# A change to a kernel

A Trainium2 kernel in Tile. Each change is traced through the code before it is run; then its result is given, and at the end why.

## The inputs

From the reference program:

~~~python
D_MODEL = 2048
BATCH = 1
SEQ = 256
DEPTH = 1
MIX_WIDTH = D_MODEL
ATTN_WIDTH = MIX_WIDTH // 2
SSM_WIDTH = MIX_WIDTH - ATTN_WIDTH
HEAD_DIM = 64
N_Q_HEADS = ATTN_WIDTH // HEAD_DIM
KV_RATIO = 8
N_KV_HEADS = N_Q_HEADS // KV_RATIO
KV_DIM = N_KV_HEADS * HEAD_DIM
WINDOW = 128
SSM_GROUP = 16
N_SSM_GROUPS = SSM_WIDTH // SSM_GROUP
STATE = 64
IN_COLS = ATTN_WIDTH + 2 * KV_DIM + SSM_WIDTH
D_FF = ((8 * D_MODEL // 3 + 255) // 256) * 256
CONV_WIDTH = 3
EPS = 1e-6
NEG = -1e30
kernel_name = "hybrid_swa_s5_convffn_sandwich_adaln"
_drawn_inputs = setup_inputs
def setup_inputs(seed: int = 0) -> dict:
    key = jax.random.key(seed)
    ks = jax.random.split(key, 32)
    nrm = jax.random.normal
    G, P, H = N_SSM_GROUPS, STATE, SSM_GROUP
    return {
        "x": nrm(ks[0], (BATCH, SEQ, D_MODEL), jnp.float32),
        "c": nrm(ks[1], (BATCH, D_MODEL), jnp.float32),
        "w_ada": nrm(ks[2], (DEPTH, D_MODEL, 6 * D_MODEL), jnp.float32) * (0.5 * D_MODEL ** -0.5),
        "b_ada": nrm(ks[3], (DEPTH, 6 * D_MODEL), jnp.float32) * 0.02,
        "g_pre_mix": 1.0 + 0.1 * nrm(ks[4], (DEPTH, D_MODEL), jnp.float32),
        "g_post_mix": 1.0 + 0.1 * nrm(ks[5], (DEPTH, D_MODEL), jnp.float32),
        "w_in": nrm(ks[6], (DEPTH, D_MODEL, IN_COLS), jnp.float32) * D_MODEL ** -0.5,
        "attn_sinks": nrm(ks[7], (DEPTH, N_Q_HEADS), jnp.float32),
        "lam_re": -0.5 + 0.01 * nrm(ks[8], (DEPTH, G, P), jnp.float32),
        "lam_im": jnp.pi * jnp.arange(P, dtype=jnp.float32)[None, None, :]
                  + 0.01 * nrm(ks[9], (DEPTH, G, P), jnp.float32),
        "log_step": jax.random.uniform(ks[10], (DEPTH, G), jnp.float32,
                                       minval=math.log(1e-3), maxval=math.log(1e-1)),
        "ssm_b_re": nrm(ks[11], (DEPTH, G, P, H), jnp.float32) * (2 * H) ** -0.5,
        "ssm_b_im": nrm(ks[12], (DEPTH, G, P, H), jnp.float32) * (2 * H) ** -0.5,
        "ssm_c_re": nrm(ks[13], (DEPTH, G, H, P), jnp.float32) * 0.5,
        "ssm_c_im": nrm(ks[14], (DEPTH, G, H, P), jnp.float32) * 0.5,
        "ssm_d": nrm(ks[15], (DEPTH, G, H), jnp.float32),
        "w_glu": nrm(ks[16], (DEPTH, SSM_WIDTH, SSM_WIDTH), jnp.float32) * SSM_WIDTH ** -0.5,
        "g_attn_out": 1.0 + 0.1 * nrm(ks[17], (DEPTH, ATTN_WIDTH), jnp.float32),
        "g_ssm_out": 1.0 + 0.1 * nrm(ks[18], (DEPTH, SSM_WIDTH), jnp.float32),
        "w_out": nrm(ks[19], (DEPTH, MIX_WIDTH, D_MODEL), jnp.float32) * MIX_WIDTH ** -0.5,
        "g_pre_ffn": 1.0 + 0.1 * nrm(ks[20], (DEPTH, D_MODEL), jnp.float32),
        "g_post_ffn": 1.0 + 0.1 * nrm(ks[21], (DEPTH, D_MODEL), jnp.float32),
        "w_up": nrm(ks[22], (DEPTH, D_MODEL, 2 * D_FF), jnp.float32) * D_MODEL ** -0.5,
        "conv_w": nrm(ks[23], (DEPTH, CONV_WIDTH, 2 * D_FF), jnp.float32) * CONV_WIDTH ** -0.5,
        "conv_b": nrm(ks[24], (DEPTH, 2 * D_FF), jnp.float32) * 0.01,
        "w_down": nrm(ks[25], (DEPTH, D_FF, D_MODEL), jnp.float32) * D_FF ** -0.5,
    }
def setup_inputs(seed=0):
    import zlib
    import numpy as np
    out = dict(_drawn_inputs(seed))
    spreads = {}
    factors = {'attn_sinks': 3.227, 'lam_re': 8.0, 'conv_b': 7.389}
    for name, (base, spread) in spreads.items():
        noise = np.random.default_rng([zlib.crc32(name.encode()), seed]).standard_normal(out[name].shape)
        drawn = base * np.exp(spread * noise) if base else spread * noise
        out[name] = __import__('jax').numpy.asarray(drawn.astype(out[name].dtype))
    for name, factor in factors.items():
        out[name] = (out[name] * factor).astype(out[name].dtype)
    return out
~~~

## The kernel

This version passes the check below. Parts that the changes do not touch are left out, as marked.

~~~python
import math
from contextlib import ExitStack
import concourse.bass as bass
import concourse.tile as tile
from concourse import mybir
from concourse._compat import with_exitstack
F32 = mybir.dt.float32
F32R = mybir.dt.float32r
AF = mybir.ActivationFunctionType
ALU = mybir.AluOpType
AX = mybir.AxisListType
PSUM = bass.MemoryType.PSUM
DRAM = bass.MemoryType.DRAM
P = 128
D = 2048
KD = D // P
S = 256
FF = 5632
KF = FF // P
HD = 64
T = 8
NC = S // T
NQ = 32
SH = 16
EPS = 1e-6
NEG = -1e30
LATE = 11
MAGIC = 12582912.0
TWO_PI = 2.0 * math.pi
# ... lines 30 to 32 left out
SH_M, SC_M, GT_M, SH_F, SC_F, GT_F = range(6)
# ... lines 34 to 39 left out
C1W = _off
def dap(ap, offset, dims):
    return bass.AP(tensor=ap.tensor, offset=ap.offset + offset, ap=[list(d) for d in dims])
@with_exitstack
def decoder_layer(ctx: ExitStack, tc: tile.TileContext, i, out):
    nc = tc.nc
    ctx.enter_context(tc.manual_schedule(engines={mybir.EngineType.SP}))
    V, A, G, PE = nc.vector, nc.scalar, nc.gpsimd, nc.tensor
    const = ctx.enter_context(tc.tile_pool(name="const", bufs=1, reuse_waits="tile"))
    rawp = ctx.enter_context(tc.tile_pool(name="rawp", bufs=5, reuse_waits="tile"))
    keep = ctx.enter_context(tc.tile_pool(name="keep", bufs=1, reuse_waits="tile"))
    dram = ctx.enter_context(tc.tile_pool(name="dram", bufs=1, space=DRAM))
    psum = ctx.enter_context(tc.tile_pool(name="psum", bufs=1, space=PSUM))
    def bank(b, name):
        return psum.tile([P, 512], F32, tag=f"b{b}", name=name)
    cnt = [0]
    def raw(src, cols, name, q=None):
        cnt[0] += 1
        t = rawp.tile([P, 2048], F32, tag="raw", name=f"{name}_{cnt[0]}")
        (q or nc.sync).dma_start(t[:, :cols], src)
        return t
    c1 = const.tile([P, C1W], F32, name="c1")
    nc.sync.dma_start(c1, i["consts"])
    def col(name):
        o_, w_ = C1[name]
        return c1[:, o_:o_ + w_]
    ident = col("ident")
    x1 = keep.tile([P, 2, D], F32, tag="x", name="x1")
    for tt in range(2):
        nc.sync.dma_start(x1[:, tt], i["x"][:, tt])
    stat = const.tile([P, 64], F32, name="stat")
    neg_half = const.tile([P, 2], F32, name="neg_half")
    V.memset(neg_half, -0.5)
    ones = const.tile([P, 32], F32, name="ones")
    V.memset(ones, 1.0)
    e_col = const.tile([P, NQ], F32, name="e_col")
    V.memset(e_col, math.e)
    csil = const.tile([P, KD], F32, name="csil")
# ... lines 78 to 82 left out
    s0.enter_context(tc.manual_schedule(engines={mybir.EngineType.Pool}))
    cpad = const.tile([P, KD, 32], F32, name="cpad")
    G.memset(cpad, 0.0)
    G.tensor_copy(cpad[:, :, 0], csil)
    cbc = keep.tile([P, D], F32, tag="cbc", name="cbc")
    def bcast_rows(src_cols, dst, b0):
        for n4 in range(4):
            ps = bank(b0 + n4 % 2, "ps_bc")
            for j in range(4):
                k = 4 * n4 + j
                PE.matmul(ps[:, j * P:(j + 1) * P], lhsT=src_cols[:, k:k + 1].to_broadcast([P, P]), rhs=ident,
                          start=True, stop=True)
            A.copy(dst[:, n4 * 512:(n4 + 1) * 512], ps)
    bcast_rows(csil, cbc, 6)
    ada = const.tile([P, 6 * KD], F32, name="ada")
    def ada_granule(vec, m, cbc=cbc):
        return ada_sum(vec, m, raw(i["w_ada"][vec, m], 2048, f"ada{vec}"), cbc)
    def ada_sum(vec, m, t, cbc=cbc):
        return V.tensor_tensor_reduce(t, t, cbc, 1.0, 0.0, ALU.mult, ALU.add,
                                      accum_out=ada[:, vec * KD + m:vec * KD + m + 1])
    def acol(vec, m):
        return ada[:, vec * KD + m:vec * KD + m + 1]
    bp1 = const.tile([P, 6 * KD], F32, name="bp1")
    V.tensor_scalar_add(bp1, col("bT"), 1.0)
    shift = const.tile([P, 2, KD], F32, name="shift")
    scale = const.tile([P, 2, KD], F32, name="scale")
    def scale_col(which, vec, g, m):
        V.tensor_scalar(scale[:, which, m:m + 1], acol(vec, m), bp1[:, vec * KD + m:vec * KD + m + 1],
                        col(g)[:, m:m + 1], ALU.add, ALU.mult)
    def shift_col(which, vec, m):
        V.tensor_add(shift[:, which, m:m + 1], acol(vec, m), col("bT")[:, vec * KD + m:vec * KD + m + 1])
    def rstd_of(dst, sums, width, n):
        V.tensor_scalar(dst, sums, 1.0 / n, EPS, ALU.mult, ALU.add)
        G.tensor_tensor(dst, dst, neg_half[:, :width], ALU.pow)
    def act_scale(dst, src, s_):
        A.activation(dst, src, AF.Copy, scale=s_)
    act = ctx.enter_context(tc.tile_pool(name="act", bufs=1, reuse_waits="tile"))
    s1 = ExitStack()
    p1 = s1.enter_context(tc.tile_pool(name="p1", bufs=1, reuse_waits="tile"))
    p2 = s1.enter_context(tc.tile_pool(name="p2", bufs=1, reuse_waits="tile"))
    hT = [act.tile([P, 8, S], F32, tag=f"A{j}", name=f"hT{j}") for j in range(2)]
    xsq = p1.tile([P, 2, D], F32, tag="Z0", name="xsq")
    czd = p2.tile([P, 2048], F32, tag="X", name="czd")
    rbc = czd[:, 1664:1664 + S]
    for tt in range(2):
        V.tensor_tensor_reduce(xsq[:, tt], x1[:, tt], x1[:, tt], 1.0, 0.0, ALU.mult, ALU.add, accum_out=stat[:, tt:tt + 1])
    edt = const.tile([P, NQ], F32, name="edt")
    G.tensor_tensor(edt, e_col, col("log_step"), ALU.pow)
    rstd_of(stat[:, 2:4], stat[:, 0:2], 2, D)
    for tt in range(2):
        for k in range(0, KD, 4):
# ... lines 134 to 136 left out
            A.copy(hT[k // 8][:, k % 8:k % 8 + 4, tt * P:(tt + 1) * P], ps.rearrange("p (a b) -> p a b", a=4))
    def norm_rows(dst, r, ps):
        for tt in range(2):
            diag = xsq[:, 0, tt * P:(tt + 1) * P]
            V.tensor_scalar_mul(diag, ident, r[:, tt:tt + 1])
            PE.matmul(ps[:, tt * P:(tt + 1) * P], lhsT=ones[:, :1].to_broadcast([P, P]), rhs=diag, start=True, stop=True)
        A.copy(dst, ps[:, :S])
    norm_rows(rbc, stat[:, 2:4], bank(7, "ps_rn"))
    t1 = p1.tile([P, 4096], F32, tag="Z1", name="t1")
    t1o = [0]
    kdd = dram.tile([T, P, P], F32, name="kdd")
    def tmp1(*dims):
        n = math.prod(dims)
        t = t1[:, t1o[0]:t1o[0] + n]
        t1o[0] += n
        if len(dims) > 1:
            names = "abcd"[:len(dims)]
            t = t.rearrange(f"p ({' '.join(names)}) -> p {' '.join(names)}", **dict(zip(names, dims)))
        return t
    scA, shA, winA = {}, {}, {}
    def ld_ada(k):
        scA[k] = raw(i["w_ada"][SC_M, k], 2048, "scm")
        shA[k] = raw(i["w_sh"][k], 2048, "wsh")
    def ld_win(k):
        winA[k] = raw(i["w_in_a"][k], 1792, "win")
# ... lines 162 to 181 left out
    half_pi = const.tile([P, 1], F32, name="half_pi")
    V.memset(half_pi, math.pi / 2)
    A.activation(sn, rr, AF.Sin)
    A.activation(cs, ab, AF.Sin, scale=-1.0, bias=half_pi)
    pw = [const.tile([P, NQ, T + 1], F32, name=f"pw{r}") for r in range(3)]
# ... lines 187 to 223 left out
    bb = p1.tile([P, 2, NQ, SH], F32, tag="bb", name="bb")
# ... lines 225 to 233 left out
    QN = 4
    def cmul(dst, p_re, p_im, m_re, m_im, op, tmp, e=V):
        e.tensor_mul(dst, p_re, m_re)
        e.tensor_mul(tmp, p_im, m_im)
        e.tensor_tensor(dst, dst, tmp, op)
    def bp(t):
        return t.unsqueeze(3).to_broadcast([P, QN, T, SH])
    def bm(t):
        return t.unsqueeze(2).to_broadcast([P, QN, T, SH])
    W = p1.tile([P, NQ, 2, P], F32, tag="WM", name="W")
    tmp = tmp1(QN, T, SH)
    wts = {}
    def w_chunk(qc):
        qs = slice(qc * QN, (qc + 1) * QN)
        wt = wts[qc] = act.tile([P, 2, QN, T, SH], F32, tag=f"B{qc % 2}", name=f"wt{qc}")
        rr_, ri_ = rv[0][:, qs], rv[1][:, qs]
        br_, bi_ = bb[:, 0, qs], bb[:, 1, qs]
        cmul(wt[:, 0], bp(rr_), bp(ri_), bm(br_), bm(bi_), ALU.subtract, tmp)
        cmul(wt[:, 1], bp(rr_), bp(ri_), bm(bi_), bm(br_), ALU.add, tmp)
    def w_turn(qc, q2):
        wt = wts[qc]
        ps = bank(7, "ps_wt")
        for qq in range(2):
            for r in range(2):
                PE.transpose(ps[:, (qq * 2 + r) * P:(qq * 2 + r + 1) * P],
                             wt[:, r, q2 * 2 + qq].rearrange("p a b -> p (a b)"), ident)
        q = qc * QN + q2 * 2
        A.copy(W[:, q:q + 2].rearrange("p a b c -> p (a b c)"), ps)
    bd = p2.tile([P, 2, NQ, 2 * SH], F32, tag="V", name="bd")
    G.memset(bd, 0.0)
    dd = p2.tile([P, T, SH], F32, name="dd")
    G.dma_start(dd, i["d_diag"])
    mask = p2.tile([P, 3 * P], F32, name="mask")
# ... lines 267 to 271 left out
    Z = []
    def z_chunk(qc, e=V, ztmp=ztmp):
        if qc == 0:
            Z.extend(p1.tile([P, NQ, T, SH], F32, tag=f"Z{r}", name=f"Z{r}") for r in range(2))
        qs = slice(qc * QN, (qc + 1) * QN)
        pr, pi, pn = (pw[r][:, qs, :T] for r in range(3))
        cr_, ci_ = c_in[:, 0, qs], c_in[:, 1, qs]
        cmul(Z[0][:, qs], bp(pr), bp(pi), bm(cr_), bm(ci_), ALU.subtract, ztmp, e)
        cmul(Z[1][:, qs], bp(pn), bp(pr), bm(cr_), bm(ci_), ALU.subtract, ztmp, e)
    W_AT = (2, 3, 4, 5, 6, 7, 8, 9)
    Z_AT = (10, 11, 12, 13, 14, 15)
    accA = [bank(b, f"accA{b}") for b in range(7)]
    part = [const.tile([P, P], F32, name=f"part{r}") for r in range(2)]
    wb = {}
    def ld_winb(k4):
        wb[k4] = raw(i["w_in_b"][k4], 2048, "winb")
    def shift_rows(m):
        t = shA.pop(m)
        ps = bank(7, "ps_sh")
        for k in range(KD):
            j = k % 4
            PE.matmul(ps[32 * j:32 * j + 32, :P], lhsT=cpad[:, k], rhs=t[:, k * P:(k + 1) * P], start=(k < 4),
                      stop=(k >= KD - 4), tile_position=(0, 32 * j), skip_group_check=True)
        A.copy(part[m % 2], ps[:, :P])
        return ps
    def shift_sum(m, ps):
        PE.matmul(ps[:, P:P + 1], lhsT=part[m % 2], rhs=ones[:, :1], start=True, stop=True, skip_group_check=True)
        A.activation(shift[:, 0, m:m + 1], ps[:, P:P + 1], AF.Identity, bias=col("bT")[:, SH_M * KD + m:SH_M * KD + m + 1])
        hk = hT[m // 8][:, m % 8]
        A.activation(hk, hk, AF.Identity, bias=shift[:, 0, m:m + 1])
    def proj_a(k, cts):
        hk = hT[k // 8][:, k % 8]
        for ct in cts:
            PE.matmul(accA[ct // 2][:, (ct % 2) * S:(ct % 2 + 1) * S], lhsT=winA[k][:, ct * P:(ct + 1) * P], rhs=hk,
                      start=(k == 0 and ct % 2 == 0), stop=(k == KD - 1), skip_group_check=True)
    with tc.manual_schedule(engines={mybir.EngineType.PE}):
        for k in range(-1, KD):
# ... lines 309 to 342 left out
            if n == W_AT[-1] + 1:
                for g2 in range(2):
                    A.copy(bd[g2 * HD:(g2 + 1) * HD, :, :, g2 * SH:(g2 + 1) * SH], bb[g2 * HD:(g2 + 1) * HD])
                kd = p1.tile([P, T, P], F32, tag="bb", name="kd")
# ... lines 347 to 349 left out
            if n == KD - 1:
                ld_winb(0)
        sv.close()
    s1m = ExitStack()
    s1m.enter_context(tc.manual_schedule(engines={mybir.EngineType.PE, mybir.EngineType.DVE, mybir.EngineType.Activation}))
    late_ada = [(vec, m) for vec in (GT_M, SC_F) for m in range(KD)]
    ada_in = []
    def ld(n=1):
        for vec, m in late_ada[:n]:
            ada_in.append((vec, m, raw(i["w_ada"][vec, m], 2048, f"ada{vec}")))
        del late_ada[:n]
    def do(n=1):
        for _ in range(n):
            ada_sum(*ada_in.pop(0))
    def do_pool():
        vec, m, t = ada_in.pop(0)
        G.tensor_mul(t, t, cbc)
        ada_pool.append((vec, m, t))
    def do_act():
        vec, m, t = ada_pool.pop(0)
        A.activation(t, t, AF.Copy, accum_out=acol(vec, m))
    ada_pool = []
    accB = []
    def mm_winb(k4, kk):
        if k4 + kk == 0:
            accB.extend(bank(b, f"accB{b}") for b in (5, 6))
        wt = wb[k4]
        k = 4 * k4 + kk
        for ct in range(4):
            PE.matmul(accB[ct // 2][:, (ct % 2) * S:(ct % 2 + 1) * S], lhsT=wt[:, kk * 512 + ct * P:kk * 512 + (ct + 1) * P],
                      rhs=hT[k // 8][:, k % 8], start=(k == 0 and ct % 2 == 0), stop=(k == KD - 1), skip_group_check=True)
    uT = act.tile([P, 8, T, NC], F32, tag="B0", name="uT")
    ud = dram.tile([8, T, SH, 8, NC], F32, name="ud")
    U = act.tile([P, 64, NC], F32, tag="B1", name="U")
# ... lines 384 to 388 left out
    kT = p2.tile([P, S], F32, name="kT")
    vT = p2.tile([P, S], F32, name="vT")
    A.copy(kT, accA[4][:, :S])
    A.copy(vT, accA[4][:, S:])
    qT = p2.tile([P, 8, S], F32, tag="X", name="qT")
    def q_tiles(b, e):
        e(qT[:, 2 * b:2 * b + 2].rearrange("p a b -> p (a b)"), (accA[5], accA[6], *accB)[b])
# ... lines 396 to 402 left out
    vtok = p2.tile([P, 2, P], F32, name="vtok")
    def v_tok():
        ps = bank(4, "ps_vt")
        for tt in range(2):
            PE.transpose(ps[:, tt * P:(tt + 1) * P], vT[:, tt * P:(tt + 1) * P], ident)
        A.copy(vtok.rearrange("p a b -> p (a b)"), ps[:, :2 * P])
    def k_half(half):
        ps = bank((7, 0)[half], "ps_k")
# ... lines 411 to 421 left out
    Vs = []
    def vt(vb):
        return W[:, vb * 8:vb * 8 + 2].rearrange("p a b c -> p (a b) c")
    def v_bank(vb):
        ps = bank((2, 3, 4, 7)[vb], "ps_v")
        for b4 in range(4):
            for q4 in range(4):
                q, g2 = vb * 8 + (b4 // 2) * 4 + q4, b4 % 2
                PE.matmul(ps[32 * q4:32 * q4 + 32, b4 * P:(b4 + 1) * P], lhsT=U[:, 2 * q + g2],
                          rhs=W[:, q, :, g2 * HD:(g2 + 1) * HD], start=True, stop=True, tile_position=(0, 32 * q4),
                          skip_group_check=True)
        V.tensor_copy(vt(vb).rearrange("p (q r) (g s) -> p q r g s", q=2, g=2),
                      ps.rearrange("p (q g r s) -> p q r g s", q=2, g=2, r=2))
    def v_turn(vb):
        if vb == 0:
            Vs.append(p2.tile([P, NQ, 2, NC], F32, tag="V", name="Vs"))
        ps = bank((2, 3, 4, 7)[vb], "ps_vtr")
        for q2 in range(2):
            for r in range(2):
                PE.transpose(ps[:, (r * 2 + q2) * P:(r * 2 + q2 + 1) * P], vt(vb)[:, q2 * 2 + r], ident)
        A.copy(Vs[0][:, vb * 8:vb * 8 + 8].rearrange("p q r c -> p r q c"), ps.rearrange("p (r q c) -> p r q c", r=2, q=8))
    a8 = p2.tile([P, 2, NQ, 2], F32, name="a8")
    for r in range(2):
        G.tensor_copy(a8[:, 0, :, r], pw[0][:, :, T])
        G.tensor_copy(a8[:, 1, :, r], pw[2 - r][:, :, T])
    st1 = p2.tile([P, NQ, 2], F32, name="st1")
    st2 = p2.tile([P, NQ, 2], F32, name="st2")
    cur = [1]
    def scan(n):
        X = Vs[0]
        for c in range(cur[0], min(cur[0] + n, NC - 1)):
            V.tensor_mul(st1, X[:, :, :, c - 1], a8[:, 0])
            V.tensor_mul(st2, X[:, :, ::-1, c - 1], a8[:, 1])
            V.tensor_add(st1, st1, X[:, :, :, c])
            V.tensor_add(X[:, :, :, c], st1, st2)
        cur[0] += n
    X2 = []
    CH = NC // 2
    def x2_half(ch):
        if ch == 0:
            X2.extend(act.tile([P, NQ // 2, 2, 2, NC], F32, tag=t, name=f"X2{t}") for t in ("A0", "B0"))
            for half in range(2):
                G.memset(X2[half], 0.0)
        c0 = max(ch * CH, 1)
        for half in range(2):
            for g2 in range(2):
                rows = slice(g2 * HD, (g2 + 1) * HD)
                (V.tensor_copy if ch and g2 else A.copy)(
                    X2[half][rows, :, :, g2, c0:(ch + 1) * CH],
                    Vs[0][rows, half * 16:half * 16 + 16, :, c0 - 1:(ch + 1) * CH - 1])
    M = []
    def toeplitz():
        for ii in range(T):
            nc.sync.dma_start(M[0][ii * SH:(ii + 1) * SH, :, ii * SH:],
                              dap(kdd, 0, [[P, SH], [SH * P, 64], [1, P - ii * SH]]))
    def m_zero():
        M.append(p1.tile([P, 64, P], F32, tag="WM", name="M"))
        for n in range(4):
            G.memset(M[0][:, n * 16:n * 16 + 16], 0.0)
    ast = p2.tile([P, 8, 2, 8], F32, name="ast")
    pss, prob, pts = {}, {}, {}
    def att_scores(hp):
        pss[hp] = [bank(((0, 1), (5, 6))[hp > 3 and hp % 2][h2], "ps_s") for h2 in range(2)]
        for qs, ks, os_ in ((slice(0, P), slice(0, P), slice(0, P)), (slice(P, S), slice(0, S), slice(P, 3 * P))):
            for h2 in range(2):
                rows = slice(h2 * HD, (h2 + 1) * HD)
                PE.matmul(pss[hp][h2][:, os_], lhsT=qT[rows, hp, qs], rhs=kT[rows, ks], start=True, stop=True,
                          tile_position=(h2 * HD, 0), skip_group_check=True)
    def att_max(hp):
        if hp > 1 and hp % 3 == 2:
            s_ = prob[hp] = p1.tile([P, 2, 3 * P], F32, tag="bb", name="s_")
        else:
            s_ = prob[hp] = p2.tile([P, 2, 3 * P], F32, tag="s", name="s_", bufs=2)
        st = ast[:, hp]
        for h2 in range(2):
            sink = col("sinks")[:, hp + 8 * h2:hp + 8 * h2 + 1]
            for b, bs in ((0, slice(0, P)), (1, slice(P, 3 * P))):
                V.tensor_tensor_reduce(s_[:, h2, bs], pss[hp][h2][:, bs], mask[:, bs], HD ** -0.5, sink, ALU.add, ALU.max,
                                       accum_out=st[:, h2, 4 + b:5 + b])
        V.tensor_scalar_mul(st[:, :, 0:2], st[:, :, 4:6], -1.0)
        for h2 in range(2):
            for b, bs in ((0, slice(0, P)), (1, slice(P, 3 * P))):
                A.activation(s_[:, h2, bs], s_[:, h2, bs], AF.Exp, bias=st[:, h2, b:b + 1], accum_out=st[:, h2, 2 + b:3 + b])
            A.activation(st[:, h2, 4:6], st[:, h2, 0:2], AF.Exp, bias=col("sinks")[:, hp + 8 * h2:hp + 8 * h2 + 1])
    def att_norm(hp):
        st, s_ = ast[:, hp], prob[hp]
        V.tensor_add(st[:, :, 2:4], st[:, :, 2:4], st[:, :, 4:6])
        V.reciprocal(st[:, :, 2:4], st[:, :, 2:4])
        for h2 in range(2):
            for b, bs in ((0, slice(0, P)), (1, slice(P, 3 * P))):
                if hp > 3 or hp < 2:
                    V.tensor_scalar_mul(s_[:, h2, bs], s_[:, h2, bs], st[:, h2, 2 + b:3 + b])
                elif h2:
                    G.tensor_scalar_mul(s_[:, h2, bs], s_[:, h2, bs], st[:, h2, 2 + b:3 + b])
                else:
                    act_scale(s_[:, h2, bs], s_[:, h2, bs], st[:, h2, 2 + b:3 + b])
    def pv(hp, heads=(0, 1)):
        s_ = prob[hp]
        pT = pts.setdefault(hp, [])
        for h2 in heads:
            psp = bank((4, 3 if hp < 4 else 4)[h2], "ps_p")
            for b in range(3):
                PE.transpose(psp[:, b * P:(b + 1) * P], s_[:, h2, b * P:(b + 1) * P], ident)
            pT.append(p2.tile([P, 3 * P], F32, tag="pT", name="pT", bufs=2))
            A.copy(pT[h2], psp[:, :3 * P])
    def att_out(hp):
        pT = pts.pop(hp)
        o = bank(7, "ps_o")
        for tk, kt, pb, first, last in ((slice(0, P), 0, 0, True, True), (slice(P, S), 0, 1, True, False),
                                        (slice(P, S), 1, 2, False, True)):
            for h2 in range(2):
                rows = slice(h2 * HD, (h2 + 1) * HD)
                PE.matmul(o[rows, tk], lhsT=vtok[:, kt, rows], rhs=pT[h2][:, pb * P:(pb + 1) * P], start=first, stop=last,
                          tile_position=(0, h2 * HD), skip_group_check=True)
        A.copy(qT[:, hp], o[:, :S])
    zys = []
    def y_block(yb):
        if yb == 0:
            zys.append(p2.tile([P, 2, T, 8, SH], F32, tag="V", name="zy"))
        ps = bank((2, 3)[yb % 2], "ps_y")
        for n4 in range(4):
            n = yb * 4 + n4
            cs_ = slice(n4 * P, (n4 + 1) * P)
            for g4 in range(4):
                PE.matmul(ps[32 * g4:32 * g4 + 32, cs_], lhsT=U[:, 4 * n + g4], rhs=M[0][:, 4 * n + g4], start=True, stop=False,
                          tile_position=(0, 32 * g4), skip_group_check=True)
            for r in range(2):
                for q2 in range(2):
                    q = 2 * n + q2
                    PE.matmul(ps[HD * q2:HD * q2 + HD, cs_], lhsT=X2[q // 16][:, q % 16, r].rearrange("p a b -> p (a b)"),
                              rhs=Z[r][:, q].rearrange("p a b -> p (a b)"), start=False, stop=(r == 1),
                              tile_position=(0, HD * q2), skip_group_check=True)
        psy[yb] = ps
    psy = {}
    def y_out(yb):
        ps = psy.pop(yb)
        n8 = (yb % 2) * 4
        V.tensor_copy(zys[0][:, yb // 2, :, n8:n8 + 4].rearrange("p j n h -> p n j h"),
                      ps.rearrange("p (n j h) -> p n j h", n=4, j=T))
    zTs = []
    def z_part(n):
        if n == 0:
            zTs.append(act.tile([P, 2, 4, NC, T], F32, tag="B1", name="zT"))
        zT = zTs[0]
        ps = bank((3, 0, 1, 2)[n], "ps_z")
        for jj in range(4):
            PE.transpose(ps[:, jj * P:(jj + 1) * P], zys[0][:, n // 2, (n % 2) * 4 + jj].rearrange("p a b -> p (a b)"), ident)
        A.activation(zT[:, n // 2, :, :, (n % 2) * 4:(n % 2) * 4 + 4].rearrange("p a c j -> p (a c) j"),
                     ps.rearrange("p (j m) -> p m j", j=4), AF.Gelu_apprx_tanh)
    wg_ = []
    def ld_glu():
        wg_.append(raw(i["w_glu"][len(wg_)], 2048, "wglu"))
    psq_a = []
    mh = [None, None]
    ml = [None, None]
    def sum_rows(ps, sq, m):
        for tt in range(2):
            PE.matmul(ps[:, tt:tt + 1], lhsT=sq[:, tt * P:(tt + 1) * P], rhs=ones[:, :1], start=(m == 0 and tt == 0),
                      stop=(m == 7), skip_group_check=True)
    def att_halves(m):
        if m == 0:
            psq_a.append(bank(7, "psq_a"))
            mh[0] = act.tile([P, 8, S], F32R, tag="A1", name="mh0")
        sq = p2.tile([P, 3 * P], F32, tag="pT", name="sqa", bufs=2)[:, :S]
        A.activation(sq, qT[:, m], AF.Square)
        sum_rows(psq_a[0], sq, m)
        A.activation(mh[0][:, m], qT[:, m], AF.Copy, scale=col("g_attn")[:, m:m + 1])
    def att_lows():
        ml[0] = act.tile([P, 8, S], F32R, tag="A0", name="ml0")
        for m in range(8):
            V.scalar_tensor_tensor(ml[0][:, m], qT[:, m], col("g_attn")[:, m:m + 1], mh[0][:, m].bitcast(F32), ALU.mult,
                                   ALU.subtract)
    def B(k4, *kks):
        for kk in kks:
            mm_winb(k4, kk)
# ... lines 597 to 615 left out
    att_max(1)
    B(0, 2)
    att_out(0)
    do_pool()
    ld()
    B(0, 3)
    att_norm(1)
    scan(3)
    pv(1)
# ... lines 625 to 627 left out
    scan(3)
    att_out(1)
    toeplitz()
    ld_winb(3)
    do()
    ld()
    B(1, 1, 2)
    att_norm(2)
    scan(4)
    do_pool()
    do_act()
    pv(2)
    att_scores(3)
    ld()
    B(1, 3)
    att_max(3)
    scan(5)
    att_out(2)
    x2_half(0)
    B(2, 0)
    do()
    att_norm(3)
    do_act()
    B(2, 1)
    do_pool()
    ld()
    pv(3)
    scan(5)
    B(2, 2)
    att_out(3)
    ld()
    scan(5)
    B(2, 3)
    do()
    ld()
    do_act()
    scan(NC)
    B(3, 0, 1, 2, 3)
    x2_half(1)
    do()
    ld()
    q_tiles(2, A.copy)
    q_tiles(3, V.tensor_copy)
    att_scores(4)
    att_max(4)
    att_scores(5)
    att_max(5)
    y_block(0)
    att_norm(4)
    att_scores(6)
    y_out(0)
    att_max(6)
    y_block(1)
    att_norm(5)
    pv(4)
    y_out(1)
    att_scores(7)
    att_out(4)
    att_max(7)
    do()
    ld()
    ld_glu()
    y_block(2)
    pv(5)
    att_norm(6)
    att_out(5)
    y_out(2)
    do()
    ld()
    ld_glu()
    y_block(3)
    pv(6)
    att_norm(7)
    att_out(6)
    y_out(3)
    do()
    ld()
    ld_glu()
    z_part(0)
    z_part(1)
    pv(7)
    z_part(2)
    z_part(3)
    att_out(7)
    ld_glu()
    do()
    for m in range(8):
        att_halves(m)
    att_lows()
    zT = zTs[0]
    s1m.close()
    pin = [False]
    def row_bcast(src_cols, dst):
        cnt[0] += 1
        row = dram.tile([KD, P], F32, name=f"row_{cnt[0]}")
        nc.sync.dma_start(row.rearrange("k p -> p k"), src_cols)
        nc.sync.dma_start(dst, dap(row, 0, [[0, P], [1, D]]))
        return dst
    def split(hi, lo, src):
        a_ = A.copy(hi, src)
        v_ = V.tensor_sub(lo, src, hi.bitcast(F32))
        if pin[0]:
            tc.keep_in_program_order(a_)
            tc.keep_in_program_order(v_)
    s1.close()
    s2 = ExitStack()
    hilo = ctx.enter_context(tc.tile_pool(name="hilo", bufs=5, reuse_waits="tile"))
    hilox = s2.enter_context(tc.tile_pool(name="hilox", bufs=3, reuse_waits="tile"))
    nhl = [0]
    def hl(src, name, last=False):
        pool = hilox if not last and nhl[0] % 8 > 4 else hilo
        nhl[0] += 1
        h = pool.tile([P, 1024], F32R, tag="hi", name=f"h_{name}")
        l = pool.tile([P, 1024], F32R, tag="lo", name=f"l_{name}")
        split(h, l, src)
        return h, l
    p3 = s2.enter_context(tc.tile_pool(name="p3", bufs=1, reuse_waits="tile"))
    zh = act.tile([P, 8, S], F32R, tag="B0", name="zh")
    zl = p3.tile([P, 8, S], F32R, tag="zl", name="zl")
    zf = zT.rearrange("p n m c j -> p (n m) (c j)")
    for m in range(0, 8, 2):
        split(zh[:, m:m + 2], zl[:, m:m + 2], zf[:, m:m + 2])
    nrm = const.tile([P, 4, 2], F32, name="nrm")
    V.tensor_scalar(nrm[:, 0], psq_a[0][:, :2], 1.0 / 1024, EPS, ALU.mult, ALU.add)
    V.reciprocal(nrm[:, 1], nrm[:, 0])
    V.tensor_scalar_mul(nrm[:, 2], nrm[:, 0], EPS)
    ssm = zf
    psq = bank(7, "psq_s")
    for c2 in range(4):
        wg = wg_[c2]
        for cc in range(2):
            ct = 2 * c2 + cc
            wh, wl = hl(wg[:, cc * 1024:(cc + 1) * 1024], "glu")
            ps = bank(ct % 4, "ps_g")
            n = 0
            for k in range(8):
                for l_, r_ in ((wh, zh), (wh, zl), (wl, zh)):
                    PE.matmul(ps[:, :S], lhsT=l_[:, k * P:(k + 1) * P], rhs=r_[:, k], start=(n == 0), stop=(n == 23))
                    n += 1
            sg = p3.tile([P, S], F32, tag="sg", name="sg", bufs=2)
            A.activation(sg, ps[:, :S], AF.Sigmoid)
            V.tensor_mul(ssm[:, ct], sg, zf[:, ct])
            sq = p3.tile([P, S], F32, tag="sq", name="sqs", bufs=4)
            A.activation(sq, ssm[:, ct], AF.Square)
            sum_rows(psq, sq, ct)
    V.tensor_scalar(nrm[:, 3], psq[:, :2], 1.0 / 1024, EPS, ALU.mult, ALU.add)
    V.tensor_mul(nrm[:, 3], nrm[:, 3], nrm[:, 1])
    G.tensor_tensor(nrm[:, 3], nrm[:, 3], neg_half, ALU.pow)
    r_ssm = bank(6, "r_ssm")
    for tt in range(2):
        diag = p3.tile([P, P], F32, tag="diag", name="diag", bufs=2)
        V.tensor_scalar_mul(diag, ident, nrm[:, 3, tt:tt + 1])
        PE.matmul(r_ssm[:, tt * P:(tt + 1) * P], lhsT=ones[:, :1].to_broadcast([P, P]), rhs=diag,
                  start=True, stop=True)
    mh[1] = act.tile([P, 8, S], F32R, tag="B0", name="mh1")
    ml[1] = p3.tile([P, 8, S], F32R, tag="zh", name="ml1")
    for m in range(8):
        V.scalar_tensor_tensor(ssm[:, m], ssm[:, m], col("g_ssm")[:, m:m + 1], r_ssm[:, :S], ALU.mult, ALU.mult)
        if m % 2:
            split(mh[1][:, m - 1:m + 1], ml[1][:, m - 1:m + 1], ssm[:, m - 1:m + 1])
    def proj_held(acc, held, tt):
        tk = slice(tt * P, (tt + 1) * P)
        for n in range(4):
            half, n2 = n // 2, n % 2
            mine = [h_ for h_ in held if h_[7] == half]
            for g, (_, kk, nk, hi, lo, wh, wl, _) in enumerate(mine):
                for a_, b_, last in ((hi, wh, False), (hi, wl, False), (lo, wh, True)):
                    PE.matmul(acc[tt * 4 + n], lhsT=a_[:, tk], rhs=b_[:, n2 * 512:(n2 + 1) * 512],
                              start=False, stop=(kk == nk - 1 and last))
    def proj_tokens(acc, kk, nk, hi, lo, wh, wl, half, tts=(0, 1)):
        for tt in tts:
            tk = slice(tt * P, (tt + 1) * P)
            for a_, b_, first, last in ((hi, wh, True, False), (hi, wl, False, False), (lo, wh, False, True)):
                for n2 in range(2):
                    PE.matmul(acc[tt * 4 + half * 2 + n2], lhsT=a_[:, tk], rhs=b_[:, n2 * 512:(n2 + 1) * 512],
                              start=(kk == 0 and first), stop=(kk == nk - 1 and last))
    TAIL = 3
    acc = [bank(b, f"mix{b}") for b in range(8)]
    held = []
    G1 = None
    for k in range(KD):
# ... lines 809 to 820 left out
        if G1 is None and len(late_ada) + len(ada_in) <= KD:
            g1c = p3.tile([P, KD], F32, name="g1c")
            V.tensor_add(g1c, ada[:, GT_M * KD:(GT_M + 1) * KD], bp1[:, GT_M * KD:(GT_M + 1) * KD])
            V.tensor_mul(g1c, g1c, col("g_post_mix"))
            G1 = row_bcast(g1c, p3.tile([P, D], F32, name="G1"))
    ld(len(late_ada))
    do(len(ada_in))
    for k in range(KD):
        scale_col(1, SC_F, "g_pre_ffn", k)
    def hl_up(f, vg, pinned=False):
        wu = raw(i["w_up"][f, vg], 2048, "wup")
        pin[0] = pinned
        r = [hl(wu[:, half * 1024:(half + 1) * 1024], "wup", True) for half in range(2)]
        pin[0] = False
        return r
    ups = [hl_up(0, 0)]
    def finish_rows(pool, tt, acc, Gr, dst, o, eps, store=None):
        cnt[0] += 1
        prod = rawp.tile([P, D], F32, tag="raw", name=f"prod_{cnt[0]}")
        for n in range(4):
            sl = slice(n * 512, (n + 1) * 512)
            junk = pool.tile([P, 512], F32, tag="junk", name="junk", bufs=1)
# ... lines 843 to 853 left out
    h2h = [act.tile([P, 8, S], F32R, tag=t, name=f"h2h{t}") for t in ("A1", "A0")]
    h2l = [act.tile([P, 8, S], F32R, tag=t, name=f"h2l{t}") for t in ("B0", "B1")]
    for tt in range(2):
        proj_held(acc, held, tt)
    for tt in range(2):
        finish_rows(p3, tt, acc, G1, x1, 8 + 16 * tt, nrm[:, 2, tt:tt + 1])
        o = 16 + 16 * tt
        for n in range(4):
            junk = p3.tile([P, 512], F32, tag="junk", name="junk", bufs=1)
            A.activation(junk, x1[:, tt, n * 512:(n + 1) * 512], AF.Square, accum_out=stat[:, o + n:o + n + 1])
        V.reduce_sum(stat[:, o + 4:o + 5], stat[:, o:o + 4], axis=AX.X)
        rstd_of(stat[:, o + 5:o + 6], stat[:, o + 4:o + 5], 1, D)
        hfs = p3.tile([P, KD, P], F32, tag=("zl", "zh")[tt], name="hfs")
        diag = p3.tile([P, P], F32, tag="diag", name="diag", bufs=2)
        V.tensor_scalar_mul(diag, ident, stat[:, o + 5:o + 6])
        for k4 in range(4):
            ps = bank(tt * 4 + k4, "ps_x2")
            for kk in range(4):
                k = k4 * 4 + kk
# ... lines 873 to 881 left out
    p4 = ctx.enter_context(tc.tile_pool(name="p4", bufs=1, reuse_waits="tile"))
    ffa = p4.tile([P, KF, S], F32, name="ffa")
    cw = p4.tile([P, 2, KF, 4], F32, name="cw")
    G.dma_start(cw, i["conv"])
    csum = p4.tile([P, 2, LATE, 3], F32, name="csum")
    rlate = p4.tile([P, 2, LATE], F32, name="rlate")
    blate = p4.tile([P, 2, LATE, 3], F32, name="blate")
# ... lines 889 to 898 left out
        ps = bank((2 * f + vg) % 6, "ps_u")
# ... lines 900 to 910 left out
    def add_shift():
        for m in range(KD):
            h, l = h2h[m // 8][:, m % 8], h2l[m // 8][:, m % 8]
            t = p4.tile([P, S], F32, tag=f"y{m % 2}", name="h2t", bufs=2)
            V.scalar_tensor_tensor(t, l.bitcast(F32), shift[:, 1, m:m + 1], h.bitcast(F32), ALU.add, ALU.add)
            split(h, l, t)
    def late_sum(n):
        f, vg = LATE - 1 - n // 2, n % 2
        t = raw(i["w_up_t"][f, vg], 2048, "wupt")
        V.tensor_tensor_reduce(t, t, shbc[0], 1.0, 0.0, ALU.mult, ALU.add, accum_out=rlate[:, vg, f:f + 1])
        V.tensor_scalar_mul(blate[:, vg, f], csum[:, vg, f], rlate[:, vg, f:f + 1])
        y = ffa[:, KF - 1 - f if vg else f]
        V.tensor_add(y[:, :2], y[:, :2], blate[:, vg, f, :2])
        A.activation(y[:, 2:], y[:, 2:], AF.Identity, bias=blate[:, vg, f, 2:3])
        if vg:
            A.activation(y, y, AF.Gelu_apprx_tanh)
            V.tensor_mul(ffa[:, f], y, ffa[:, f])
    shbc = []
    for f in range(KF):
        if f == LATE:
            add_shift()
        for vg in range(2):
# ... lines 933 to 935 left out
            else:
                y = p4.tile([P, S], F32, tag=f"y{vg}", name=f"y{vg}", bufs=2)
# ... lines 938 to 940 left out
            if n < 2 * LATE:
                if n % 4 != 3 and n - n // 4 < KD:
# ... lines 943 to 946 left out
                    if n - n // 4 == KD - 1:
                        shbc.append(row_bcast(shift[:, 1], keep.tile([P, D], F32, tag="cbc", name="shbc")))
# ... lines 949 to 955 left out
    g2c = p4.tile([P, KD], F32, name="g2c")
    acc = [bank(b, f"dn{b}") for b in range(8)]
    held = []
    for f in range(KF):
        wd = raw(i["w_down"][f], 2048, "wdn")
        if f == 4:
            cbc = row_bcast(csil, act.tile([P, D], F32, tag="A1", name="cbc2"))
        if f > 4 and f % 2 and f // 2 - 2 < KD:
            ada_granule(GT_F, f // 2 - 2, cbc)
        if f == 2 * KD + 4:
            V.tensor_add(g2c, ada[:, GT_F * KD:], bp1[:, GT_F * KD:])
            V.tensor_mul(g2c, g2c, col("g_post_ffn"))
            G2 = row_bcast(g2c, act.tile([P, D], F32, tag="A0", name="G2"))
        fh = p4.tile([P, S], F32R, tag="fh", name="fh", bufs=3)
        fl = p4.tile([P, S], F32R, tag="fl", name="fl", bufs=3)
# ... lines 971 to 978 left out
    for tt in range(2):
        proj_held(acc, held, tt)
    for tt in range(2):
# ... lines 982 to 988 left out
    def cols(v):
        return v.reshape(-1, P).T
    def state(v):
        return v.reshape(NQ, 2, HD).transpose(1, 2, 0).reshape(P, NQ)
# ... lines 993 to 1011 left out
    def state4(v):
        return v.reshape(NQ, 2, HD, SH).transpose(1, 2, 0, 3).reshape(P, 1, NQ, SH)
# ... lines 1014 to 1023 left out
    wg = w_glu[0][zfeat][:, zfeat]
# ... lines 1025 to 1033 left out
def kernel(**inputs):
# ... lines 1035 to 1039 left out
    for name, a in _layout(**{k: np.asarray(v) for k, v in inputs.items()}).items():
        arrays[f"in_{name}_dram"] = a
        args[name] = nc.dram_tensor(f"in_{name}_dram", a.shape, mybir.dt.from_np(a.dtype), kind="ExternalInput").ap()
    out = nc.dram_tensor("out_0_dram", (S, D), F32, kind="ExternalOutput").ap()
# ... lines 1044 to 1048 left out
~~~

## The check

Each version is built for the chip and then run in the instruction-level simulator with its race detector on. The run must end, and the outputs must be finite and agree with the reference within bounds. A version can fail by a data race, a semaphore race, a deadlock, NaN or inf, wrong values, a read of memory that it has not written, or a refusal by the build. The simulator fills memory that was never written with NaN and refuses most reads of bytes that still belong to an earlier tile. Tile gives a tile its slot at its first write; tiles of one tag take their slots in the order in which the code first writes them, while other ready work may be reordered; a deadlock over slots is found when the kernel is built. The race detector takes semaphore waits and drains, with what follows from them, as order. Queue order serves between TensorE's matmuls and transposes, except in the row-tile case below; on another engine it does not order a compute instruction's write after an earlier compute instruction's read, whatever the distance. It also counts as data races, when nothing orders them, two engines on one PSUM bank and 32-partition quadrant, reads included; two matmuls from different row tiles of one tiling mode into one bank and quadrant; and two Pool instructions in which different Q7 cores both read or both write the same 16 partitions, the cores being counted from each operand's start partition. A wait on an engine's compute instruction covers its earlier compute instructions. Most reads of SBUF or PSUM bytes last written under another tensor's name are refused, padding included.

## Change 1, to the kernel above

~~~diff
--- before.py
+++ after.py
@@ -118,8 +118,10 @@
         A.activation(dst, src, AF.Copy, scale=s_)
     act = ctx.enter_context(tc.tile_pool(name="act", bufs=1, reuse_waits="tile"))
     s1 = ExitStack()
+    s1p = ExitStack()
     p1 = s1.enter_context(tc.tile_pool(name="p1", bufs=1, reuse_waits="tile"))
-    p2 = s1.enter_context(tc.tile_pool(name="p2", bufs=1, reuse_waits="tile"))
+    p2b = s1.enter_context(tc.tile_pool(name="p2b", bufs=1, reuse_waits="tile"))
+    p2 = s1p.enter_context(tc.tile_pool(name="p2", bufs=1, reuse_waits="tile", side="right"))
     hT = [act.tile([P, 8, S], F32, tag=f"A{j}", name=f"hT{j}") for j in range(2)]
     xsq = p1.tile([P, 2, D], F32, tag="Z0", name="xsq")
     czd = p2.tile([P, 2048], F32, tag="X", name="czd")
@@ -259,7 +261,7 @@
                              wt[:, r, q2 * 2 + qq].rearrange("p a b -> p (a b)"), ident)
         q = qc * QN + q2 * 2
         A.copy(W[:, q:q + 2].rearrange("p a b c -> p (a b c)"), ps)
-    bd = p2.tile([P, 2, NQ, 2 * SH], F32, tag="V", name="bd")
+    bd = p2b.tile([P, 2, NQ, 2 * SH], F32, tag="V", name="bd")
     G.memset(bd, 0.0)
     dd = p2.tile([P, T, SH], F32, name="dd")
     G.dma_start(dd, i["d_diag"])
@@ -350,6 +352,19 @@
             if n == KD - 1:
                 ld_winb(0)
         sv.close()
+    pin = [False]
+    def row_bcast(src_cols, dst):
+        cnt[0] += 1
+        row = dram.tile([KD, P], F32, name=f"row_{cnt[0]}")
+        nc.sync.dma_start(row.rearrange("k p -> p k"), src_cols)
+        nc.sync.dma_start(dst, dap(row, 0, [[0, P], [1, D]]))
+        return dst
+    def split(hi, lo, src):
+        a_ = A.copy(hi, src)
+        v_ = V.tensor_sub(lo, src, hi.bitcast(F32))
+        if pin[0]:
+            tc.keep_in_program_order(a_)
+            tc.keep_in_program_order(v_)
     s1m = ExitStack()
     s1m.enter_context(tc.manual_schedule(engines={mybir.EngineType.PE, mybir.EngineType.DVE, mybir.EngineType.Activation}))
     late_ada = [(vec, m) for vec in (GT_M, SC_F) for m in range(KD)]
@@ -434,18 +449,18 @@
                       ps.rearrange("p (q g r s) -> p q r g s", q=2, g=2, r=2))
     def v_turn(vb):
         if vb == 0:
-            Vs.append(p2.tile([P, NQ, 2, NC], F32, tag="V", name="Vs"))
+            Vs.append(p2b.tile([P, NQ, 2, NC], F32, tag="V", name="Vs"))
         ps = bank((2, 3, 4, 7)[vb], "ps_vtr")
         for q2 in range(2):
             for r in range(2):
                 PE.transpose(ps[:, (r * 2 + q2) * P:(r * 2 + q2 + 1) * P], vt(vb)[:, q2 * 2 + r], ident)
         A.copy(Vs[0][:, vb * 8:vb * 8 + 8].rearrange("p q r c -> p r q c"), ps.rearrange("p (r q c) -> p r q c", r=2, q=8))
-    a8 = p2.tile([P, 2, NQ, 2], F32, name="a8")
+    a8 = p2b.tile([P, 2, NQ, 2], F32, name="a8")
     for r in range(2):
         G.tensor_copy(a8[:, 0, :, r], pw[0][:, :, T])
         G.tensor_copy(a8[:, 1, :, r], pw[2 - r][:, :, T])
-    st1 = p2.tile([P, NQ, 2], F32, name="st1")
-    st2 = p2.tile([P, NQ, 2], F32, name="st2")
+    st1 = p2b.tile([P, NQ, 2], F32, name="st1")
+    st2 = p2b.tile([P, NQ, 2], F32, name="st2")
     cur = [1]
     def scan(n):
         X = Vs[0]
@@ -509,12 +524,7 @@
         V.reciprocal(st[:, :, 2:4], st[:, :, 2:4])
         for h2 in range(2):
             for b, bs in ((0, slice(0, P)), (1, slice(P, 3 * P))):
-                if hp > 3 or hp < 2:
-                    V.tensor_scalar_mul(s_[:, h2, bs], s_[:, h2, bs], st[:, h2, 2 + b:3 + b])
-                elif h2:
-                    G.tensor_scalar_mul(s_[:, h2, bs], s_[:, h2, bs], st[:, h2, 2 + b:3 + b])
-                else:
-                    act_scale(s_[:, h2, bs], s_[:, h2, bs], st[:, h2, 2 + b:3 + b])
+                V.tensor_scalar_mul(s_[:, h2, bs], s_[:, h2, bs], st[:, h2, 2 + b:3 + b])
     def pv(hp, heads=(0, 1)):
         s_ = prob[hp]
         pT = pts.setdefault(hp, [])
@@ -537,7 +547,7 @@
     zys = []
     def y_block(yb):
         if yb == 0:
-            zys.append(p2.tile([P, 2, T, 8, SH], F32, tag="V", name="zy"))
+            zys.append(p2b.tile([P, 2, T, 8, SH], F32, tag="V", name="zy"))
         ps = bank((2, 3)[yb % 2], "ps_y")
         for n4 in range(4):
             n = yb * 4 + n4
@@ -586,9 +596,10 @@
         A.activation(sq, qT[:, m], AF.Square)
         sum_rows(psq_a[0], sq, m)
         A.activation(mh[0][:, m], qT[:, m], AF.Copy, scale=col("g_attn")[:, m:m + 1])
-    def att_lows():
-        ml[0] = act.tile([P, 8, S], F32R, tag="A0", name="ml0")
-        for m in range(8):
+    def att_lows(m0, m1):
+        if m0 == 0:
+            ml[0] = act.tile([P, 8, S], F32R, tag="A0", name="ml0")
+        for m in range(m0, m1):
             V.scalar_tensor_tensor(ml[0][:, m], qT[:, m], col("g_attn")[:, m:m + 1], mh[0][:, m].bitcast(F32), ALU.mult,
                                    ALU.subtract)
     def B(k4, *kks):
@@ -613,61 +624,62 @@
     for vb in range(4):
         v_turn(vb)
     m_zero()
+    do_pool()
+    ld()
     att_max(1)
     B(0, 2)
     att_out(0)
-    do_pool()
-    ld()
     B(0, 3)
+    scan(3)
     att_norm(1)
-    scan(3)
     pv(1)
+    do()
+    ld()
     att_scores(2)
     B(1, 0)
     att_max(2)
-    scan(3)
+    scan(4)
     att_out(1)
     toeplitz()
+    do_pool()
+    ld()
     ld_winb(3)
-    do()
-    ld()
     B(1, 1, 2)
     att_norm(2)
-    scan(4)
-    do_pool()
     do_act()
     pv(2)
+    scan(2)
     att_scores(3)
+    do_pool()
     ld()
     B(1, 3)
     att_max(3)
-    scan(5)
+    scan(4)
     att_out(2)
+    B(2, 0, 1)
     x2_half(0)
-    B(2, 0)
-    do()
     att_norm(3)
     do_act()
-    B(2, 1)
     do_pool()
     ld()
     pv(3)
-    scan(5)
+    scan(6)
     B(2, 2)
     att_out(3)
-    ld()
-    scan(5)
+    do_act()
     B(2, 3)
     do()
     ld()
-    do_act()
+    do_pool()
+    ld()
     scan(NC)
     B(3, 0, 1, 2, 3)
+    do_act()
     x2_half(1)
-    do()
-    ld()
     q_tiles(2, A.copy)
     q_tiles(3, V.tensor_copy)
+    do_pool()
+    ld()
     att_scores(4)
     att_max(4)
     att_scores(5)
@@ -676,6 +688,7 @@
     att_norm(4)
     att_scores(6)
     y_out(0)
+    do_act()
     att_max(6)
     y_block(1)
     att_norm(5)
@@ -683,56 +696,40 @@
     y_out(1)
     att_scores(7)
     att_out(4)
+    att_norm(6)
     att_max(7)
-    do()
+    do_act()
     ld()
     ld_glu()
     y_block(2)
+    do()
     pv(5)
-    att_norm(6)
     att_out(5)
     y_out(2)
+    att_halves(0)
+    att_halves(1)
+    ld_glu()
+    ld()
+    y_block(3)
+    att_norm(7)
+    y_out(3)
+    pv(6)
+    att_out(6)
     do()
-    ld()
     ld_glu()
-    y_block(3)
-    pv(6)
-    att_norm(7)
-    att_out(6)
-    y_out(3)
-    do()
-    ld()
-    ld_glu()
+    ld()
     z_part(0)
     z_part(1)
     pv(7)
     z_part(2)
     z_part(3)
     att_out(7)
-    ld_glu()
-    do()
-    for m in range(8):
-        att_halves(m)
-    att_lows()
+    s1.close()
     zT = zTs[0]
-    s1m.close()
-    pin = [False]
-    def row_bcast(src_cols, dst):
-        cnt[0] += 1
-        row = dram.tile([KD, P], F32, name=f"row_{cnt[0]}")
-        nc.sync.dma_start(row.rearrange("k p -> p k"), src_cols)
-        nc.sync.dma_start(dst, dap(row, 0, [[0, P], [1, D]]))
-        return dst
-    def split(hi, lo, src):
-        a_ = A.copy(hi, src)
-        v_ = V.tensor_sub(lo, src, hi.bitcast(F32))
-        if pin[0]:
-            tc.keep_in_program_order(a_)
-            tc.keep_in_program_order(v_)
-    s1.close()
     s2 = ExitStack()
     hilo = ctx.enter_context(tc.tile_pool(name="hilo", bufs=5, reuse_waits="tile"))
     hilox = s2.enter_context(tc.tile_pool(name="hilox", bufs=3, reuse_waits="tile"))
+    pz = s2.enter_context(tc.tile_pool(name="pz", bufs=1, reuse_waits="tile"))
     nhl = [0]
     def hl(src, name, last=False):
         pool = hilox if not last and nhl[0] % 8 > 4 else hilo
@@ -741,48 +738,69 @@
         l = pool.tile([P, 1024], F32R, tag="lo", name=f"l_{name}")
         split(h, l, src)
         return h, l
+    glu = []
+    def glu_hl():
+        ct = len(glu)
+        glu.append(hl(wg_[ct // 2][:, (ct % 2) * 1024:(ct % 2 + 1) * 1024], "glu"))
+    zh = act.tile([P, 8, S], F32R, tag="B0", name="zh")
+    zl = pz.tile([P, 8, S], F32R, tag="zl", name="zl")
+    zf = zT.rearrange("p n m c j -> p (n m) (c j)")
+    ssm = zf
+    glu_hl()
+    ld_glu()
+    for m in range(0, 4, 2):
+        split(zh[:, m:m + 2], zl[:, m:m + 2], zf[:, m:m + 2])
+    glu_hl()
+    for m in range(4, 8, 2):
+        split(zh[:, m:m + 2], zl[:, m:m + 2], zf[:, m:m + 2])
+    for m in range(2, 8):
+        att_halves(m)
+    att_lows(0, 8)
+    s1p.close()
     p3 = s2.enter_context(tc.tile_pool(name="p3", bufs=1, reuse_waits="tile"))
-    zh = act.tile([P, 8, S], F32R, tag="B0", name="zh")
-    zl = p3.tile([P, 8, S], F32R, tag="zl", name="zl")
-    zf = zT.rearrange("p n m c j -> p (n m) (c j)")
-    for m in range(0, 8, 2):
-        split(zh[:, m:m + 2], zl[:, m:m + 2], zf[:, m:m + 2])
     nrm = const.tile([P, 4, 2], F32, name="nrm")
     V.tensor_scalar(nrm[:, 0], psq_a[0][:, :2], 1.0 / 1024, EPS, ALU.mult, ALU.add)
     V.reciprocal(nrm[:, 1], nrm[:, 0])
     V.tensor_scalar_mul(nrm[:, 2], nrm[:, 0], EPS)
-    ssm = zf
     psq = bank(7, "psq_s")
-    for c2 in range(4):
-        wg = wg_[c2]
-        for cc in range(2):
-            ct = 2 * c2 + cc
-            wh, wl = hl(wg[:, cc * 1024:(cc + 1) * 1024], "glu")
-            ps = bank(ct % 4, "ps_g")
-            n = 0
-            for k in range(8):
-                for l_, r_ in ((wh, zh), (wh, zl), (wl, zh)):
-                    PE.matmul(ps[:, :S], lhsT=l_[:, k * P:(k + 1) * P], rhs=r_[:, k], start=(n == 0), stop=(n == 23))
-                    n += 1
-            sg = p3.tile([P, S], F32, tag="sg", name="sg", bufs=2)
-            A.activation(sg, ps[:, :S], AF.Sigmoid)
-            V.tensor_mul(ssm[:, ct], sg, zf[:, ct])
-            sq = p3.tile([P, S], F32, tag="sq", name="sqs", bufs=4)
-            A.activation(sq, ssm[:, ct], AF.Square)
-            sum_rows(psq, sq, ct)
+    sqs = {}
+    for ct in range(8):
+        if ct < 6:
+            glu_hl()
+        wh, wl = glu[ct]
+        ps = bank(ct % 4, "ps_g")
+        n = 0
+        for k in range(8):
+            for l_, r_ in ((wh, zh), (wh, zl), (wl, zh)):
+                PE.matmul(ps[:, :S], lhsT=l_[:, k * P:(k + 1) * P], rhs=r_[:, k], start=(n == 0), stop=(n == 23))
+                n += 1
+            if k == 3 and ct > 0:
+                sum_rows(psq, sqs[ct - 1], ct - 1)
+        sg = p3.tile([P, S], F32, tag="sg", name="sg", bufs=2)
+        A.activation(sg, ps[:, :S], AF.Sigmoid)
+        V.tensor_mul(ssm[:, ct], sg, zf[:, ct])
+        sqs[ct] = p3.tile([P, S], F32, tag="sq", name="sqs", bufs=4)
+        A.activation(sqs[ct], ssm[:, ct], AF.Square)
+        if ct < 4 and ada_in:
+            do()
+        if late_ada:
+            ld()
+    sum_rows(psq, sqs[7], 7)
+    s1m.close()
     V.tensor_scalar(nrm[:, 3], psq[:, :2], 1.0 / 1024, EPS, ALU.mult, ALU.add)
     V.tensor_mul(nrm[:, 3], nrm[:, 3], nrm[:, 1])
     G.tensor_tensor(nrm[:, 3], nrm[:, 3], neg_half, ALU.pow)
-    r_ssm = bank(6, "r_ssm")
+    ps = bank(6, "r_ssm")
     for tt in range(2):
         diag = p3.tile([P, P], F32, tag="diag", name="diag", bufs=2)
         V.tensor_scalar_mul(diag, ident, nrm[:, 3, tt:tt + 1])
-        PE.matmul(r_ssm[:, tt * P:(tt + 1) * P], lhsT=ones[:, :1].to_broadcast([P, P]), rhs=diag,
-                  start=True, stop=True)
+        PE.matmul(ps[:, tt * P:(tt + 1) * P], lhsT=ones[:, :1].to_broadcast([P, P]), rhs=diag, start=True, stop=True)
+    r_ssm = p3.tile([P, S], F32, name="r_ssm")
+    A.copy(r_ssm, ps[:, :S])
     mh[1] = act.tile([P, 8, S], F32R, tag="B0", name="mh1")
     ml[1] = p3.tile([P, 8, S], F32R, tag="zh", name="ml1")
     for m in range(8):
-        V.scalar_tensor_tensor(ssm[:, m], ssm[:, m], col("g_ssm")[:, m:m + 1], r_ssm[:, :S], ALU.mult, ALU.mult)
+        V.scalar_tensor_tensor(ssm[:, m], ssm[:, m], col("g_ssm")[:, m:m + 1], r_ssm, ALU.mult, ALU.mult)
         if m % 2:
             split(mh[1][:, m - 1:m + 1], ml[1][:, m - 1:m + 1], ssm[:, m - 1:m + 1])
     def proj_held(acc, held, tt):
@@ -863,7 +881,7 @@
             A.activation(junk, x1[:, tt, n * 512:(n + 1) * 512], AF.Square, accum_out=stat[:, o + n:o + n + 1])
         V.reduce_sum(stat[:, o + 4:o + 5], stat[:, o:o + 4], axis=AX.X)
         rstd_of(stat[:, o + 5:o + 6], stat[:, o + 4:o + 5], 1, D)
-        hfs = p3.tile([P, KD, P], F32, tag=("zl", "zh")[tt], name="hfs")
+        hfs = (pz, p3)[tt].tile([P, KD, P], F32, tag=("zl", "zh")[tt], name="hfs")
         diag = p3.tile([P, P], F32, tag="diag", name="diag", bufs=2)
         V.tensor_scalar_mul(diag, ident, stat[:, o + 5:o + 6])
         for k4 in range(4):
~~~

### Trace

**Step 1. The hunks in order.**
- Pools: `p2` moves to its own stack `s1p` with `side="right"`. New `p2b` sits in `s1`.
- `bd`, `Vs`, `zy` (tag "V"), `a8`, `st1` and `st2` move from `p2` to `p2b`.
- `pin`, `row_bcast` and `split` are defined earlier, with the same text.
- `att_norm`: every head pair now normalises on VectorE. The GpSimd and ScalarE branches go.
- `att_lows(m0, m1)` takes a range and makes `ml0` (act tag A0) at `m0 == 0`.
- Main sequence: `scan`, `do`, `ld`, `do_pool`, `do_act`, `B` and `x2_half` are re-ordered. `att_norm(6)` comes before `att_max(7)`. `att_halves(0)` and `att_halves(1)` come after `y_out(2)`. One `ld_glu()` moves later.
- `s1.close()` follows `att_out(7)`. `s1m` (manual PE, DVE and Activation) stays open through the GLU loop. New pool `pz` holds `zl` and the first `hfs`.
- GLU: `glu_hl` splits two tiles ahead, `att_halves(2..7)` and `att_lows(0, 8)` follow, then `s1p.close()`. `sum_rows(psq, ...)` runs one tile late, inside the next tile's matmuls.
- `r_ssm` becomes an SBUF copy of bank 6.

**Step 2. Tag "V" and the moved tiles.** Are the moved tiles alive across `s1.close()`? `bd` is last used before `Vs` is written, `Vs` is last read by `x2_half(1)`, and `zy` by `z_part(3)`. All of these come before `s1.close()`. The order bd, Vs, zy within one tag is as before. `qT`, `vtok`, `pT` and `g_attn` products are read afterwards by `att_halves(2..7)`. `qT` and `pT` are in `p2`, which closes after `att_lows`. The split of the pools matches the lifetimes.

**Step 3. `att_norm` on VectorE.** `V.tensor_scalar_mul(s_[:, h2, bs], s_[:, h2, bs], st[:, h2, 2 + b:3 + b])` is SBUF in and out with a [P,1] scalar, legal for VectorE. The scalar comes from `V.reciprocal` on the same engine. The Trainium skill's VectorE page warns that back-to-back reads there need a semaphore, and Tile generates it for tracked tiles. No unwritten bytes are involved.

**Step 4. Ada queues.** Can `do_act` pop an empty `ada_pool`? The printed calls run: pool, pool, act, pool, act, pool, act, pool, act, pool, act, act. Depth after each is 1, 2, 1, 2, 1, 2, 1, 2, 1, 2, 1, 0. It never goes below zero. How many granules `ada_in` holds at the start lies in left-out lines. Each printed pop up to `z_part` is matched by about one `ld`, so the depth does not drift, and the later `ld(len(late_ada))` and `do(len(ada_in))` finish the rest.

**Step 5. The probability tiles.** `att_max(7)` takes tag "s" (bufs 2), as 7 % 3 is 1. Users of "s" are hp 0, 1, 3, 4, 6, 7, so hp 7 takes the slot of hp 4, whose last reader is `pv(4)`, earlier on PE. Running `att_norm(6)` first touches only hp 6's tile, whose Exp was issued in `att_max(6)`. That closes.

**Step 6. Bank 7 after the early `att_halves`.** Which tiles carry tag `b7`, with `bufs=1`?
- `att_halves`: `if m == 0: psq_a.append(bank(7, "psq_a"))`.
- `att_out`: `o = bank(7, "ps_o")`. Neither line is touched by the diff.

Running the new sequence from `att_out(5)`:
- `att_out(5)`: `ps_o` for hp 5 takes bank 7, and `A.copy(qT[:, 5], o[:, :S])` is its last reader.
- `att_halves(0)`: `psq_a` takes bank 7. `sum_rows(psq_a[0], sq, 0)` writes columns 0 and 1, `start` true for tt 0.
- `att_halves(1)`: two more matmuls add to the same columns.
- `y_block(3)`: banks 2 and 3. `pv(6)`: bank 4 for both heads.
- `att_out(6)`: a new `ps_o` asks for tag `b7`.

Is `psq_a` finished at that point? It is not. `for m in range(2, 8): att_halves(m)` runs after `att_out(7)`, and each one calls `sum_rows(psq_a[0], sq, m)` on the same tile, with `stop=(m == 7)` only at m = 7. After that `V.tensor_scalar(nrm[:, 0], psq_a[0][:, :2], ...)` reads it. A tile's release depends on all its accessors, so the sole slot of `b7` is not free until that VectorE read.

**Step 7. Could another order save it?** `s1m` holds PE in manual schedule, and it now stays open past the GLU loop. The PE queue therefore has `att_out(6)` before the matmuls of `att_halves(2..7)`. The `att_out(6)` matmul waits for the release of `psq_a`. That release waits for `sum_rows` at m = 2 to 7, which stand behind the `att_out(6)` matmul on PE. At m = 6 there is a second tie: `A.activation(sq, qT[:, 6], AF.Square)` reads the row that `att_out(6)` writes by `A.copy(qT[:, hp], o[:, :S])`. So even a free order would not help: `psq_a` cannot finish without `att_out(6)`, and `att_out(6)` cannot start without bank 7. In the earlier text all eight `att_halves` followed `att_out(7)`, so `psq_a` was opened after the last `ps_o` there. The cycle is closed in the printed lines alone.

**Step 8. Remaining places, briefly.** `zh` on tag B0 follows `X2[1]`, last read in `y_block(3)`. `mh0` on A1 follows `hT[1]`, last read by `B(3, ...)`. `ml0` on A0 follows `X2[0]`. `sqs` has four buffers and is consumed one tile late, so at most two are live. The last `sum_rows(psq, sqs[7], 7)` has `stop`. `A.copy(r_ssm, ps[:, :S])` reads bank 6, fully written over 256 columns by the two diagonal matmuls. `psq` on bank 7 in the GLU loop is made after the `nrm` reads and would be in order. Of the space, `hilo`, `hilox` and `pz` add 40, 24 and 8 KiB where `p1` frees at least WM 32 and Z0, Z1 32 plus `bb`, `p2b` and others. The total cannot be formed, so no refusal follows.

**Step 9. Weighing.** The one certain fault is the slot cycle on bank 7: `psq_a` is opened in `att_halves(0)` and held over `att_out(6)` and `att_out(7)`, both of which need that single slot. No schedule avoids it, and slot deadlocks are found while building, before any race or wrong value could appear. Space is the only rival for an earlier refusal, and nothing printed points to it. The forecast is a deadlock.

Verdict before the run: it deadlocks (chance of passing: 3 in 100).

### Result

The version deadlocked.

~~~text
DeadlockException: Deadlock detected!
Tile ps_o_2161 (needed by I-2162, InstMatmult from kernel.py::544) is waiting for a slot of tag 'b7' of pool 'psum' (bufs=1); all of that tag's slots are held by psq_a_2093.
Tile ada2_69_2172 (needed by I-2173, InstDMACopy from kernel.py::59) is waiting for a slot of tag 'raw' of pool 'rawp' (bufs=5); all of that tag's slots are held by ada2_64_2034, ada2_67_2107, wglu_65_2036, wglu_66_2105, wglu_68_2170.
If the tiles on a line above must be live at the same time, raise bufs= for their tag or give some of them another tag.
  line 1062, in kernel: with tile.TileContext(nc, schedule_with_timeline_sim=True) as tc:
~~~

## Trying a fix

Step 6 found it, and step 7 closed the cycle: ps_o_2161 of att_out(6) waits for tag b7, held by psq_a_2093. The five raw tiles that block ada2_69 follow from it. psq_a needs another bank; bank 5 is idle after att_max(7).

~~~diff
--- before.py
+++ after.py
@@ -591,5 +591,5 @@
     def att_halves(m):
         if m == 0:
-            psq_a.append(bank(7, "psq_a"))
+            psq_a.append(bank(5, "psq_a"))
             mh[0] = act.tile([P, 8, S], F32R, tag="A1", name="mh0")
         sq = p2.tile([P, 3 * P], F32, tag="pT", name="sqa", bufs=2)[:, :S]
~~~

Bank 5 last holds a score tile of head pair 7, and no later tile asks for it before the mix accumulators, which follow the nrm reads. Bank 7 then passes from ps_o to psq. wglu_65 frees a raw slot at the second glu_hl, and the loop's do() frees more. The GLU loop leaves more ada loads queued than rawp has slots, and left-out lines drain them; that and space are the remaining risks, but VectorE is free to reorder by then. Chance of passing: 72 in 100.

The patched version passed the check.

The pass confirms that the circle on `b7` was the fault and that the queued `raw` loads did not need a cure of their own; the patched version was not run on a chip. The patch cures the fault for the check. It adds no order and gives up nothing of the change: `att_halves(0)` and `att_halves(1)` stay early. The forecast's count of queued ada loads, and "left-out lines drain them", rest on lines not shown; the printed `do(len(ada_in))` sums whatever remains.

## Why change 1 failed

`psum` has `bufs=1`, so each bank tag has a single slot, and Tile frees a tile's slot only after its last accessor. The slot rule is in the code; the release rule is how Tile works. In the kernel before the change all eight `att_halves` followed `att_out(7)`, so `psq_a` was opened after the last `ps_o`.

On a chip. The build stops while the instructions are being ordered, so no program exists and nothing reaches a chip.

The trace in hindsight. Steps 6 and 7 decided it by the real cause.

Step 2 is false in "`qT`, `vtok`, `pT` and `g_attn` products are read afterwards by `att_halves(2..7)`": `vtok` and the `pT` tiles are read only in `att_out`, last by `att_out(7)`. `att_halves` takes tag `pT` only for its own `sq`, and it writes the `g_attn` products rather than reading them.

Step 6 is false in "`y_block(3)`: banks 2 and 3": `(2, 3)[yb % 2]` with yb = 3 gives bank 3 alone. Its list of the tiles with tag `b7` is also incomplete, since it leaves out `psq_s`, `ps_k` and others; none of those is asked for between `att_halves(0)` and the last read of `psq_a`.

Steps 4 and 8 rest partly on unprinted counts: the starting length of `ada_in` and the space total. The patched version keeps those pools and calls, and its pass settles both for the check.

To carry over. When an accumulating PSUM tile is opened earlier in a hand-ordered schedule, list every later tile of the same bank tag with one buffer up to the accumulator's last read. If the first write of any of them stands ahead of a remaining access of the accumulator on a hand-ordered engine, the build deadlocks. If any of them produces the accumulator's own inputs, no order can free the slot.
